# A change to a kernel

A Trainium2 kernel in raw Bass. Each change is traced through the code before it is run; then its result is given, and at the end why.

## The inputs

From the reference program:

~~~python
D_MODEL = 1024
BATCH = 1
SEQ = 256
DEPTH = 1
RET_HEADS = 4
RET_QK_DIM = 128
RET_V_DIM = 256
RET_CHUNK = 128
ROPE_BASE = 10000.0
MOBA_HEADS = 8
MOBA_HEAD_DIM = 128
MOBA_BLOCK = 256
MOBA_TOPK = 3
MOBA_Q_CHUNK = 16
D_FF = 2816
CONV_WIDTH = 3
NORM_EPS = 1e-6
RET_QK = RET_HEADS * RET_QK_DIM
RET_V = RET_HEADS * RET_V_DIM
MOBA_W = MOBA_HEADS * MOBA_HEAD_DIM
IN_SPLITS = (RET_QK, RET_QK, RET_V, RET_V, MOBA_W, MOBA_W, MOBA_W)
D_IN = RET_QK * 2 + RET_V * 2 + MOBA_W * 3
kernel_name = "hybrid_retention_moba_convffn"
_drawn_inputs = setup_inputs
def setup_inputs(seed: int = 0) -> dict:
    key = jax.random.key(seed)
    ks = jax.random.split(key, 18)
    f32 = jnp.float32
    def nrm(k, shape, fan_in):
        return jax.random.normal(k, shape, f32) * (fan_in ** -0.5)
    def gain(k, shape):
        return 1.0 + 0.02 * jax.random.normal(k, shape, f32)
    def small(k, shape):
        return 0.02 * jax.random.normal(k, shape, f32)
    L = DEPTH
    return {
        "x": jax.random.normal(ks[0], (BATCH, SEQ, D_MODEL), f32),
        "attn_norm": gain(ks[1], (L, D_MODEL)),
        "w_in": nrm(ks[2], (L, D_MODEL, D_IN), D_MODEL),
        "ret_norm_gain": gain(ks[3], (L, RET_V)),
        "ret_norm_bias": small(ks[4], (L, RET_V)),
        "moba_q_gain": gain(ks[5], (L, MOBA_HEAD_DIM)),
        "moba_k_gain": gain(ks[6], (L, MOBA_HEAD_DIM)),
        "w_ret_o": nrm(ks[7], (L, RET_V, D_MODEL), RET_V),
        "w_moba_o": nrm(ks[8], (L, MOBA_W, D_MODEL), MOBA_W),
        "w_gate": nrm(ks[9], (L, D_MODEL, 2 * D_MODEL), D_MODEL),
        "b_gate": small(ks[10], (L, 2 * D_MODEL)),
        "w_out": nrm(ks[11], (L, D_MODEL, D_MODEL), D_MODEL),
        "ffn_norm": gain(ks[12], (L, D_MODEL)),
        "w_up": nrm(ks[13], (L, D_MODEL, 2 * D_FF), D_MODEL),
        "conv_w": nrm(ks[14], (L, CONV_WIDTH, 2 * D_FF), CONV_WIDTH),
        "conv_b": small(ks[15], (L, 2 * D_FF)),
        "w_down": nrm(ks[16], (L, D_FF, D_MODEL), D_FF),
    }
def setup_inputs(seed=0):
    import zlib
    import numpy as np
    out = dict(_drawn_inputs(seed))
    spreads = {}
    factors = {'attn_norm': 3.532,
     'ret_norm_gain': 8.0,
     'ret_norm_bias': 8.0,
     'moba_q_gain': 8.0,
     'moba_k_gain': 8.0,
     'b_gate': 8.0,
     'ffn_norm': 12.365,
     'conv_b': 12.013}
    for name, (base, spread) in spreads.items():
        noise = np.random.default_rng([zlib.crc32(name.encode()), seed]).standard_normal(out[name].shape)
        drawn = base * np.exp(spread * noise) if base else spread * noise
        out[name] = __import__('jax').numpy.asarray(drawn.astype(out[name].dtype))
    for name, factor in factors.items():
        out[name] = (out[name] * factor).astype(out[name].dtype)
    return out
~~~

## The kernel

This version passes the check below. Parts that the changes do not touch are left out, as marked.

~~~python
import math
import numpy as np
import concourse.bass as bass
from concourse import mybir
from contextlib import ExitStack
P = 128
SEQ, D = 256, 1024
NT = SEQ // P
KT = D // P
RET_HEADS, RET_QK, RET_V = 4, 128, 256
MOBA_HEADS, HEAD = 8, 128
D_FF = 2816
# ... lines 13 to 37 left out
def unit(name, j):
    return UNITS[name][0] + j
# ... lines 40 to 42 left out
def hybrid_layer(nc, x, x_chan0, x_chan1, x_chan2, x_chan3, weights, gate_bias_in, cols, ident_in, mask_in, rotary_in, decay_in, out):
# ... lines 44 to 50 left out
    with ExitStack() as ctx:
        def sb(name, shape, dt=f32):
            return ctx.enter_context(nc.sbuf_tensor(name, shape, dt))
        def sem(name):
            return ctx.enter_context(nc.semaphore(name))
# ... lines 56 to 59 left out
        a_hi = sb("a_hi", [P, D_FF // P, SEQ], f32r)
        a_lo = sb("a_lo", [P, D_FF // P, SEQ], f32r)
# ... lines 62 to 81 left out
        xs, gain_col = x_head[:, 2 * KT:], x_head[:, 0:KT]
# ... lines 83 to 90 left out
        ret_t = area[:, 0:2048].rearrange("p (k s) -> p k s", k=KT)
        qr_t = area[:, 2048:3072].rearrange("p (h s) -> p h s", h=RET_HEADS)
        kr_t = area[:, 3072:4096].rearrange("p (h s) -> p h s", h=RET_HEADS)
        v_r = [part[:, KT:2 * KT, :].rearrange("p (t h) d -> p t h d", t=NT) for part in (a_hi, a_lo)]
        ret_p = [part[:, 0:6, :].rearrange("p k s -> p (k s)").rearrange("p (h s) -> p h s", h=RET_HEADS)
                 for part in (a_hi, a_lo)]
        qm_t = area[:, 2048:4096].rearrange("p (h s) -> p h s", h=MOBA_HEADS)
        km_t = area[:, 4096:6144].rearrange("p (h s) -> p h s", h=MOBA_HEADS)
        g_t = area[:, 6144:8192].rearrange("p (k s) -> p k s", k=KT)
        v_m = area[:, 6144:8192].rearrange("p (g t d) -> p g t d", g=2, t=NT)
        probs_t = area[:, 2048:5120].rearrange("p (h s) -> p h s", h=MOBA_HEADS)
        PAD = 2
        u_in = area[:, 0:2 * 4 * (PAD + SEQ)].rearrange("p (b m s) -> p b m s", b=2, m=4)
        conv = area[:, 2064:2064 + 2048].rearrange("p (b m s) -> p b m s", b=2, m=4)
        xg_hi, xg_lo = a_hi[:, 0:KT, :], a_lo[:, 0:KT, :]
        square_out = a_hi[:, 2 * KT:2 * KT + 4, :].rearrange("p k s -> p (k s)")
        square_out2 = a_lo[:, 2 * KT:2 * KT + 4, :].rearrange("p k s -> p (k s)")
        discard = a_hi[:, 2 * KT:2 * KT + 4, :].rearrange("p k (i c) -> p (k i) c", c=P)
        prod = conv[:, :, 2:4, :]
        x_tok = xs[:, :].rearrange("p (t d) -> p t d", t=NT)
        x_t = xs[:, :].rearrange("p (k s) -> p k s", k=KT)
        hn_t = area[:, 2048:4096].rearrange("p (k s) -> p k s", k=KT)
# ... lines 113 to 117 left out
        summed_ret = [part.rearrange("p (t d) -> p t d", t=NT) for part in (area[:, 0:1024], ys[:, 0:1024])]
        summed_moba = area[:, 1024:2048].rearrange("p (t d) -> p t d", t=NT)
        gate_dst = {GATE_R0: summed_ret[0], GATE_R1: summed_ret[1], GATE_M0: summed_moba, GATE_M1: summed_moba}
        gate_bias = {GATE_R0: xs[:, 1536:2048], GATE_R1: xs[:, 1536:2048], GATE_M0: ys[:, 1536:2048], GATE_M1: ys[:, 1536:2048]}
# ... lines 122 to 125 left out
        m_hi, m_lo = a_hi[:, 0:KT, :], a_lo[:, 0:KT, :]
# ... lines 127 to 132 left out
        up_planes = [[part.bitcast(u16) for part in parts]
# ... lines 134 to 137 left out
        PAIR = 2 * 3 * P
# ... lines 139 to 141 left out
        planes = [part.bitcast(u16).rearrange("p (t w c) -> p t w c", t=NT, w=2)
                  for part in (area[:, 4096:5120], ys[:, 0:1024], area[:, 4096:5120], area[:, 5120:6144])]
        turned = [part.bitcast(u16).rearrange("p (t w h s) -> p t w h s", t=NT, w=2, h=4)
                  for part in (area[:, 5120:6144], ys[:, 1024:2048], ys[:, 0:1024], xs[:, 0:1024])]
        gate_tok = [area[:, 4096 + 1024 * q:5120 + 1024 * q].rearrange("p (t d) -> p t d", t=NT) for q in range(2)]
        gate_planes = [area[:, 6144 + 1024 * q:7168 + 1024 * q].bitcast(u16).rearrange("p (t w c) -> p t w c", t=NT, w=2)
                       for q in range(2)]
# ... lines 149 to 154 stand in the diff
                       for n, cuts in enumerate(HEAD_CUTS) for q in cuts[:-1]}
        x_chan_loaded = [sem(f"x_chan_loaded{c}") for c in range(len(X_PIECES))]
        xg_hi_ready = sem("xg_hi_ready")
# ... lines 158 to 164 left out
        half_used = sem("half_used")
        bank_read = [sem(f"bank_read{s}") for s in range(2)]
        unit_made = sem("unit_made")
# ... lines 168 to 190 left out
        neg_max_ready = sem("neg_max_ready")
        exp_done = sem("exp_done")
        probs_ready = sem("probs_ready")
# ... lines 194 to 199 stand in the diff
        gate_bias_loaded = [sem(f"gate_bias_loaded{i}") for i in range(len(GATES))]
        merged_planes_ready = sem("merged_planes_ready")
        merged_was_turned = [sem(f"merged_was_turned{i}") for i in range(3)]
# ... lines 203 to 249 left out
        def wait_bank_read(eng, b, j):
            eng.wait_ge(bank_read[b % 2], 2 * (b // 2) + j + 1)
        def block_bank(b, j):
            return bank[2 * (b % 2) + j]
        def value_bank(b, t):
            return (bank[6 + t] if b == V_R0 else block_bank(b, t))[:, :]
# ... lines 256 to 262 left out
        def _(sp):
            def load_quarters(n, q0):
                q1 = q0 + HEAD_CUTS[n][1]
                part = weights[n, 32 * q0:32 * q1, :].rearrange("g (s c) -> (g s) c", c=512 * (q1 - q0))
                sp.dma_start(raw[n][:, 512 * q0:512 * q1], part).then_inc(head_loaded[n, q0], 16)
            def load_x_chan(c, piece):
                k0, k1 = X_PIECES[c]
                a, z = 2 * KT + SEQ * k0 if k0 else 0, 2 * KT + SEQ * k1
# ... lines 271 to 307 left out
            def turn_pairs(g):
                for j in range(2):
                    sp.wait_ge(pair_planes_ready, 2 * g + j + 1)
                    if g:
# ... lines 312 to 318 stand in the diff
                    sp.dma_start(gate_turned[q][:, t].rearrange("p w m s -> p (w m) s"),
                                 gate_planes[q][:, t].rearrange("p w c -> p (w c)"), transpose=True)\
                        .then_inc(gate_was_turned[q][t], 16)
            def turn_ret(t):
# ... lines 323 to 342 left out
            BIAS_LOADS = {TURN_FIRST + 5: 0, 2 * GATE_R0 + 6: 1, 2 * RET_O0 + 8: 2, 2 * GATE_M0 + 11: 3}
# ... lines 344 to 348 left out
            for n in range(2 * SLOTS, UP_LOADS):
# ... lines 350 to 352 left out
                    turn_gates(GATE_TURNS[n])
                if n in RET_TURNS:
                    turn_ret(RET_TURNS[n])
                if n in HEAD_TURNS:
# ... lines 357 to 364 stand in the diff
                if n == LATE_TURN:
                    turn_merged(2)
            def turn_up(b, t):
                sp.wait_ge(up_planes_ready, 2 * b + t + 1)
# ... lines 369 to 389 left out
        def _(pool):
# ... lines 391 to 395 left out
            def inv_sqrt(dst, src, factor, width):
                step(nc.gpsimd.tensor_scalar(dst, src, factor, EPS, ALU.mult, ALU.add))
                return nc.gpsimd.tensor_tensor(dst, dst, neg_half[:, 0:width], ALU.pow)
# ... lines 399 to 424 left out
            def split_ret(t):
                wait_unit_read(pool, unit("ret_out", RET_HEADS - 1))
# ... lines 427 to 430 left out
            for q in range(4):
                pool.wait_ge(sums_qk, 2 * (q + 1))
                inv_sqrt(inv_qk[:, q, :], ss_qk[:, q, :], 1.0 / HEAD, 8).then_inc(inv_qk_ready, 1)
# ... lines 434 to 440 left out
            pool.wait_ge(unit_made, unit("scores1", 3) + 1)
            for g in range(2):
                for j in range(2):
# ... lines 444 to 448 left out
                    part = (ys if g else xs)[:, PAIR * j:PAIR * j + PAIR]
# ... lines 450 to 452 left out
            pool.wait_ge(pairs_joined, 4)
            wait_bank_read(pool, GATE_R1, 1)
            for (k0, k1), piece in zip(X_PIECES, (x_chan0[:, 2 * KT:2 * KT + SEQ], x_chan1, x_chan2, x_chan3)):
                pool.dma_start(xs[:, SEQ * k0:SEQ * k1], piece).then_inc(x_again, 16)
# ... lines 457 to 468 left out
            wait_unit_read(pool, unit("norm_sums", 0))
# ... lines 470 to 486 left out
        def _(pe):
            mm = nc.tensor.matmul
# ... lines 489 to 506 left out
            def value_products(k):
                for b in (V_R0, V_R1):
# ... lines 509 to 525 left out
                    if kk == 3:
                        ins.then_inc(half_used, 1)
            def token_block(b, s=(h_hi, h_lo), between=None):
                for h in range(2):
# ... lines 530 to 535 left out
                    token_half([block_bank(b, t) for t in range(NT)], n, range(4 * h, 4 * h + 4), h == 0, h == 1, s)\
                        .then_inc(half_used, 1)
# ... lines 538 to 548 left out
            def channel_half(banks, n, slot, r_hi, r_lo, h, first_bank_done=None):
                hi, lo = (w.rearrange("p (k c) -> p k c", k=4) for w in w_parts(n, slot))
                for m in range(4):
                    o = banks[m // 2][:, SEQ * (m % 2):SEQ * (m % 2) + SEQ]
                    for kk in range(4):
# ... lines 554 to 557 left out
                        ins = mm(o, s_lo, r_hi[:, k, :], start=False, stop=(k == KT - 1 and m % 2 == 1))
# ... lines 559 to 561 left out
            def channel_block(b, r_hi, r_lo):
                for h in range(2):
# ... lines 564 to 567 left out
                    channel_half([block_bank(b, 0), block_bank(b, 1)], n, n % SLOTS, r_hi, r_lo, h)\
                        .then_inc(half_used, 1)
            def transposes(name, j, pieces):
                o = start_unit(name, j)
                for c, piece in enumerate(pieces):
                    ins = nc.tensor.transpose(o[:, P * c:P * c + P], piece, ident[:, :])
                ins.then_inc(unit_made, 1)
# ... lines 575 to 577 left out
            def keep_warm(count):
                for _ in range(count):
                    ins = mm(bank[7][:, :].rearrange("p (b c) -> p b c", b=4), zeros, zeros_4, start=True, stop=True)
                return ins
            keep_warm(WARM_UP).then_inc(warm_done, 1)
            def inv_rows():
# ... lines 584 to 586 left out
                for t in range(NT):
                    ins = mm(o[:, P * t:P * t + P], inv_x[:, t:t + 1].broadcast_to([P, P]), ident[:, :],
                             start=(t == 0), stop=(t == NT - 1))
                ins.then_inc(unit_made, 1)
            def tail_ret_scores():
                for h in range(RET_HEADS):
# ... lines 593 to 596 left out
                    mm(o[:, 0:SEQ], kr_t[:, h, 0:P], qr_t[:, h, :], start=True, stop=False)
                    mm(o[:, SEQ:SEQ + P], kr_t[:, h, P:SEQ], qr_t[:, h, P:SEQ], start=False, stop=True)\
                        .then_inc(unit_made, 1)
            def split_product(o, stationary, moving, start, stop):
                (s_hi, s_lo), (m_hi, m_lo) = stationary, moving
                mm(o, s_hi, m_hi, start=start, stop=False)
                mm(o, s_hi, m_lo, start=False, stop=False)
                return mm(o, s_lo, m_hi, start=False, stop=stop)
            def tail_ret_out():
                wait_bank_read(pe, V_R0, 1)
                wait_bank_read(pe, V_R1, 1)
                for h in range(RET_HEADS):
                    pe.wait_ge(ret_p_split, h + 1)
                    o = start_unit("ret_out", h)
                    v0, v1 = ([part[:, t, h, :] for part in v_r] for t in range(NT))
                    p0, p1, p2 = ([part[:, h, P * c:P * c + P] for part in ret_p] for c in range(3))
                    split_product(o[:, 0:RET_V], p0, v0, True, False)
                    split_product(o[:, RET_V:2 * RET_V], p1, v0, False, False)
                    split_product(o[:, RET_V:2 * RET_V], p2, v1, False, True).then_inc(unit_made, 1)
            def tail_scores(g):
                for j in range(4):
# ... lines 618 to 620 left out
                        pe.wait_ge(keys_scaled, 2 * g + 2)
                    o = start_unit(f"scores{g}", j)
                    mm(o[:, 0:P], qm_t[:, h, 0:P], km_t[:, h, 0:P], start=True, stop=False)
                    mm(o[:, P:P + SEQ], qm_t[:, h, P:SEQ], km_t[:, h, :], start=False, stop=True)\
# ... lines 625 to 630 stand in the diff
                for j in range(2):
# ... lines 632 to 639 stand in the diff
            for k in range(KT):
                value_products(k)
                if k == 6:
                    inv_rows()
# ... lines 644 to 653 left out
            token_block(V_M0)
            token_block(V_M1)
            tail_scores(0)
            token_block(GATE_R0)
            tail_scores(1)
            pe.wait_ge(ret_split, 4)
            token_block(RET_O0, (a_hi, a_lo))
            token_block(GATE_M0)
            token_block(GATE_R1, between=lambda: tail_moba_out(0))
            token_block(RET_O1, (a_hi, a_lo), between=lambda: tail_moba_out(1))
            wait_unit_read(pe, unit("moba_out1", 1))
            token_block(MOBA_O0, (a_hi[:, KT:2 * KT], a_lo[:, KT:2 * KT]))
            token_block(GATE_M1)
            wait_bank_free(MOBA_O1)
            for t in range(NT):
                for h in range(2):
                    n = 2 * MOBA_O1 + h
                    pe.wait_ge(lo_ready, n + 1)
                    ins = one_tile(block_bank(MOBA_O1, t)[:, :], n, t, h, [part[:, KT:2 * KT, :] for part in (a_hi, a_lo)])
                    if t == 1:
                        ins.then_inc(half_used, 1)
                    elif h == 1:
                        ins.then_inc(late_tile_summed, 1)
            for q in range(4):
# ... lines 678 to 682 left out
                elif c == 0:
                    pe.wait_ge(merged_split, 2)
                    wait_unit_read(pe, unit("merged_t1", 0))
                banks = [block_bank(OUT0 + c, 0), block_bank(OUT0 + c, 1)]
                channel_half(banks, n, n % SLOTS, m_hi, m_lo, h, out_summed if h else None).then_inc(half_used, 1)
# ... lines 688 to 690 left out
            def norm_sums():
# ... lines 692 to 694 left out
                for t in range(NT):
                    ins = mm(o[:, t:t + 1], square_sum[:, P * t:P * t + P], ones[:, 0:1], start=(t == 0), stop=(t == NT - 1))
                ins.then_inc(unit_made, 1)
            for h in range(2):
# ... lines 699 to 701 left out
                for t in range(NT):
                    if h == 0:
                        wait_bank_read(pe, OUT0, t)
                    ins = one_tile(block_bank(UP0, t)[:, :], n, t, h, (h_hi, h_lo))
                    if t == 1:
                        ins.then_inc(half_used, 1)
# ... lines 708 to 710 left out
            def up_tile(n, slot, jj, free, t, h):
                if t == 0:
                    pe.wait_ge(lo_ready, n + 1)
                if h == 0:
                    pe.wait_ge(bank_read[jj], free)
# ... lines 716 to 723 left out
                if t == 1:
                    ins.then_inc(half_used, 1)
# ... lines 726 to 734 left out
            for j in range(DOWN_HALVES):
# ... lines 736 to 740 left out
                if last:
                    for t, first, end in OUT_PIECES:
# ... lines 743 to 745 left out
                        if alone:
                            pe.wait_ge(bank_read[0], UP0 + UP_BLOCKS + 1)
                        o = bank[c0 // 256][:, 0:256] if alone else bank[4 + 2 * t + c][:, c0:c1]
                        for kk in range(2):
                            s_hi, s_lo = (a[:, 2 * j + kk, P * t:P * t + P] for a in (a_hi, a_lo))
                            mm(o, s_hi, hi[:, kk, c, c0:c1], start=(alone and kk == 0), stop=False)
                            mm(o, s_hi, lo[:, kk, c, c0:c1], start=False, stop=False)
                            ins = mm(o, s_lo, hi[:, kk, c, c0:c1], start=False, stop=(kk == 1))
                        ins.then_inc(piece_summed, 1)
                    break
                for kk, t in [(kk, t) for kk in range(2) for t in range(NT)]:
                    k = 2 * j + kk
                    s_hi, s_lo = (a[:, k, P * t:P * t + P] for a in (a_hi, a_lo))
                    for c in range(2):
                        mm(bank[4 + 2 * t + c][:, :], s_hi, hi[:, kk, c, :], start=(k == 0), stop=False)
                        mm(bank[4 + 2 * t + c][:, :], s_hi, lo[:, kk, c, :], start=False, stop=False)
                    for c in range(2):
                        ins = mm(bank[4 + 2 * t + c][:, :], s_lo, hi[:, kk, c, :], start=False,
                                 stop=(c == 1 and t == 1 and kk == 1 and j == DOWN_HALVES - 2))
                ins.then_inc(half_used, 1)
        @block.scalar
        def _(act):
            A = nc.scalar.activation
            nc.scalar.preload_act_table(ACT.Square)
            def split(n, r=None, count=None):
                r = n % SLOTS if r is None else r
                act.wait_ge(raw_loaded[r], 16 * (n // SLOTS + 1) if count is None else count)
                if not isinstance(n, int) or n >= SLOTS:
                    act.wait_ge(half_used, n - (SLOTS - 1))
                A(w_parts(n, r)[0], raw[r][:, :], ACT.Copy).then_inc(hi_ready, 1)
            def split_quarter(n, q):
# ... lines 777 to 779 left out
                A(w_parts(n)[0][:, c], raw[n][:, c], ACT.Copy).then_inc(piece_hi, 1)
            def xg_high(k):
                A(xg_hi[:, k, :], x_t[:, k, :], ACT.Identity, scale=gain_col[:, k:k + 1]).then_inc(xg_hi_ready, 1)
            for c, (k0, k1) in enumerate(X_PIECES):
                act.wait_ge(x_chan_loaded[c], 16)
                for k in range(k0, k1):
                    xg_high(k)
                    for b in (V_R0, V_R1):
                        split_quarter(2 * (k // 4) + b, k % 4)
                    if k == 5:
# ... lines 790 to 799 stand in the diff
                    act.wait_ge(inv_x_ready, t + 1)
                    h = 2 * (b - V_R0)
                    A(v_r[0][:, t, h:h + 2, :], value_bank(b, t).rearrange("p (h d) -> p h d", h=2), ACT.Identity,
                      scale=inv_x[:, t:t + 1]).then_inc(v_hi_ready, 1)
            def ret_probs_high():
                for h in range(RET_HEADS):
                    wait_unit_read(act, unit("ret_scores", h))
                    A(ret_p[0][:, h, :], ret_probs[:, h, :], ACT.Copy).then_inc(ret_p_hi_ready, 1)
            def h_high():
                for kh in range(2):
# ... lines 810 to 812 left out
                    else:
                        wait_unit_read(act, unit("inv_row", 0))
                    A(h_hi[:, k, :], hn_t[:, k, :], ACT.Copy).then_inc(h_hi_ready, 1)
            def join_words(dst, turned):
                return A(dst.bitcast(u16).rearrange("p h (s w) -> p w h s", w=2), turned, ACT.Copy)
            def scale_keys(g):
                act.wait_ge(gains_ready, 1)
                for t in range(NT):
                    act.wait_ge(heads_joined, 2 * JOIN_ORDER.index(2 + g) + t + 1)
                    part = km_t[:, 4 * g:4 * g + 4, P * t:P * t + P]
                    A(part, part, ACT.Identity, scale=col[:, COL_K_GAIN:COL_K_GAIN + 1]).then_inc(keys_scaled, 1)
            def silu_gates(b):
                act.wait_ge(half_used, 2 * b + 2)
                for t in range(NT):
                    A(gate_tok[b - G_R0][:, t], block_bank(b, t)[:, :], ACT.Silu).then_inc(bank_read[b % 2], 1)
            def square_heads(b):
                act.wait_ge(half_used, 2 * b + 2)
                if b > Q_M0:
                    act.wait_ge(sums_qk, 2 * (b - Q_M0))
                for t in range(NT):
                    for h in range(4):
                        ins = A(discard[:, 4 * t + h, :], block_bank(b, t)[:, HEAD * h:HEAD * h + HEAD], ACT.Square,
                                accum_out=ss_qk[:, b - Q_M0, 4 * t + h:4 * t + h + 1])
                    ins.then_inc(sums_qk, 1)
            def sigmoid_gates(b):
                for t in range(NT):
                    wait_bank_read(act, b, t)
                    A(gate_dst[b][:, t], gate_dst[b][:, t], ACT.Sigmoid).then_inc(gates_ready, 1)
# ... lines 841 to 846 left out
            def ret_scale():
                act.wait_ge(ret_joined, NT)
                for k in range(KT):
                    ins = A(ret_t[:, k, :], ret_t[:, k, :], ACT.Identity,
# ... lines 851 to 854 left out
            def ret_high(g):
                for j in range(2 * g, 2 * g + 2):
                    act.wait_ge(ret_gated, j + 1)
                    A(a_hi[:, 2 * j:2 * j + 2, :], ret_t[:, 2 * j:2 * j + 2, :], ACT.Copy).then_inc(ret_hi_ready, 1)
            def exps(g):
                act.wait_ge(neg_max_ready, g + 1)
                for j in range(4):
                    for c, (lo_c, hi_c) in enumerate(((0, P), (P, P + SEQ))):
                        i = 8 * g + 2 * j + c
# ... lines 864 to 871 stand in the diff
                    A(a_hi[:, k:k + 2, :], ubank(u)[:, :].rearrange("p (m s) -> p m s", m=2), ACT.Copy)\
                        .then_inc(attn_hi_ready, 1)
            def merged_join(i):
                act.wait_ge(merged_was_turned[i], 16)
                dst = merged[:, :, P * i:P * i + P] if i < 2 else merged_late
                join_words(dst, merged_turned[i % 2].rearrange("p (w k s) -> p w k s", w=2, s=P)).then_inc(merged_joined, 1)
            def merged_first_high():
                act.wait_ge(merged_joined, NT)
                A(m_hi[:, 0:4, :], merged, ACT.Copy).then_inc(merged_hi_ready, 1)
            def merged_late_high(t):
                if t == 0:
                    act.wait_ge(merged_joined, 3)
                    part = merged_late
                else:
                    u = unit("merged_t1", 0)
                    act.wait_ge(unit_made, u + 1)
                    part = ubank(u)[:, :].rearrange("p (k s) -> p k s", k=4)
                A(m_hi[:, 4:8, P * t:P * t + P], part, ACT.Copy).then_inc(merged_hi_ready, 1)
            def h2_high(i):
                wait_bank_read(act, OUT0 + i // 2, i % 2)
                for k in (2 * i, 2 * i + 1):
                    A(h_hi[:, k, :], x_t[:, k, :], ACT.Identity, scale=col[:, COL_GAIN2 + k:COL_GAIN2 + k + 1])\
                        .then_inc(h2_hi_ready, 1)
                if i == 0:
                    wait_unit_read(act, unit("merged_t1", 0))
                A(squares[:, i].rearrange("p (k s) -> p k s", k=2), x_t[:, 2 * i:2 * i + 2, :], ACT.Square)\
                    .then_inc(squares_ready, 1)
            def up_tok_read(b, t):
                if t == 0:
                    act.wait_ge(up_summed, b + 1)
                else:
                    act.wait_ge(half_used, 2 * (UP0 + b) + 2)
# ... lines 904 to 907 left out
                A(y_tok[:, t, 0:512], block_bank(UP0 + b, t)[:, :], ACT.Identity, scale=inv_x2[:, t:t + 1])\
                    .then_inc(bank_read[b % 2], 1)
            first = {
                V_R1: lambda: (ret_values_high(V_R0), ret_values_high(V_R1)),
                G_R0: lambda: silu_gates(G_R0), G_R1: lambda: silu_gates(G_R1),
# ... lines 913 to 920 stand in the diff
                V_M0: lambda: (ret_high(0), ret_high(1)), V_M1: lambda: (scale_keys(1), exps(0)),
                GATE_R0: lambda: sigmoid_gates(GATE_R0), GATE_M0: lambda: sigmoid_gates(GATE_M0),
                GATE_R1: lambda: sigmoid_gates(GATE_R1),
            }
            for b in range(OUT0):
                first.get(b, lambda: None)()
# ... lines 927 to 932 stand in the diff
                    merged_join(1)
                    merged_first_high()
                if b == K_M0:
                    ret_join()
# ... lines 937 to 943 stand in the diff
            merged_late_high(1)
            split(2 * UP0)
            split(2 * UP0 + 1)
# ... lines 947 to 953 left out
            def up_join(b):
                if b >= 2:
                    act.wait_ge(prod_ready, b - 1)
                for t in range(NT):
                    act.wait_ge(up_was_turned[b % 2][t], 16 * (b // 2 + 1))
                    A(u_in[:, b % 2, :, PAD + P * t:PAD + P * t + P].bitcast(u16).rearrange("p m (s w) -> p w m s", w=2),
                      up_turned[b % 2][t].rearrange("p (w m s) -> p w m s", w=2, m=4), ACT.Copy).then_inc(up_in_ready, 1)
            def up_scale(b):
# ... lines 962 to 964 left out
                for j in range(2):
                    for m in (2 * j, 2 * j + 1):
                        c = COL_CONV + 16 * b + 4 * m
                        ins = A(conv[:, b % 2, m, :], u_in[:, b % 2, m, PAD:PAD + SEQ], ACT.Identity,
                                scale=col[:, c + 2:c + 3], bias=col[:, c + 3:c + 4])
                    ins.then_inc(up_scaled, 1)
            def up_silu(b):
                act.wait_ge(conv_gate_done, b + 1)
                A(conv[:, b % 2, 0:2, :], conv[:, b % 2, 0:2, :], ACT.Silu).then_inc(silu_done, 1)
            def up_high(b):
                act.wait_ge(prod_ready, b + 1)
                A(a_hi[:, 2 * b:2 * b + 2, :], prod[:, b % 2, :, :], ACT.Copy).then_inc(a_hi_ready, 1)
# ... lines 977 to 996 left out
            for g in range(4):
                act.wait_ge(x_was_turned[g], 16)
                for t in range(NT):
                    A(x_tok[:, t, SEQ * g:SEQ * g + SEQ].bitcast(u16).rearrange("p (k s w) -> p w k s", k=2, w=2),
                      x_turned[g].rearrange("p (w k t s) -> p w k t s", w=2, k=2, t=NT)[:, :, :, t, :], ACT.Copy)\
                        .then_inc(x_joined, 1)
        @block.vector
        def _(dve):
            tt = nc.vector.tensor_tensor
# ... lines 1006 to 1012 left out
            def split(n, r=None):
# ... lines 1014 to 1016 left out
                tt(lo, raw[r][:, :], hi.bitcast(f32), ALU.subtract).then_inc(lo_ready, 1)
# ... lines 1018 to 1023 left out
            def xg_low(k):
                dve.wait_ge(xg_hi_ready, k + 1)
                stt(out=xg_lo[:, k, :], in0=x_t[:, k, :], scalar=gain_col[:, k:k + 1], in1=xg_hi[:, k, :].bitcast(f32),
                    op0=ALU.mult, op1=ALU.subtract).then_inc(xg_lo_ready, 1)
            def scale_tables():
                u = unit("inv_row", 0)
                dve.wait_ge(unit_made, u + 1)
# ... lines 1031 to 1042 left out
            def h_low():
                for kh in range(2):
                    k = slice(4 * kh, 4 * kh + 4)
                    dve.wait_ge(h_hi_ready, kh + 1)
                    tt(h_lo[:, k, :], hn_t[:, k, :], h_hi[:, k, :].bitcast(f32), ALU.subtract).then_inc(h_ready, 1)
# ... lines 1048 to 1060 left out
            def rotate(b):
                dve.wait_ge(half_used, 2 * b + 2)
# ... lines 1063 to 1065 left out
                for j in range(2):
                    ps = block_bank(b, j)[:, :].rearrange("p (h s) -> p h s", h=2)
# ... lines 1068 to 1070 left out
                    tt(tmp[half:P], ps[0:half], spread(sin_t, 0, half), ALU.mult).then_inc(bank_read[b % 2], 1)
            def rotate_sums(b):
                for j in range(2):
                    wait_bank_read(dve, b, j)
                    dst = rotated(b)[:, 2 * j:2 * j + 2, :]
                    tt(dst, dst, sine_parts(j), ALU.add).then_inc(rot_ready, 1)
                dve.wait_ge(rot_ready, 2 * (b - Q_R) + 2)
            def decays():
                dve.wait_ge(tables_loaded, 48)
                for h in range(RET_HEADS):
                    u = unit("ret_scores", h)
                    dve.wait_ge(unit_made, u + 1)
# ... lines 1083 to 1089 left out
            def ret_values_low(b):
                for t in range(NT):
                    dve.wait_ge(v_hi_ready, 2 * (b - V_R0) + t + 1)
                    h = 2 * (b - V_R0)
                    stt(out=v_r[1][:, t, h:h + 2, :], in0=value_bank(b, t).rearrange("p (h d) -> p h d", h=2),
                        scalar=inv_x[:, t:t + 1], in1=v_r[0][:, t, h:h + 2, :].bitcast(f32),
                        op0=ALU.mult, op1=ALU.subtract).then_inc(bank_read[b % 2], 1)
            def group_stats():
                for h in range(RET_HEADS):
                    dve.wait_ge(unit_made, unit("ret_out", h) + 1)
# ... lines 1100 to 1116 left out
            def qk_norm(b):
# ... lines 1118 to 1121 left out
                for t in range(NT):
                    tt(qn[:, q % 2, t].rearrange("p (h d) -> p h d", h=4),
                       block_bank(b, t)[:, :].rearrange("p (h d) -> p h d", h=4),
                       inv_qk[:, q, 4 * t:4 * t + 4].unsqueeze(2).broadcast_to([P, 4, HEAD]), ALU.mult)\
                        .then_inc(bank_read[b % 2], 1)
            def join_heads(q):
# ... lines 1128 to 1133 left out
                for t in range(NT):
                    dst = (qm_t if q < 2 else km_t)[:, 4 * (q % 2):4 * (q % 2) + 4, P * t:P * t + P]
                    nc.vector.tensor_copy(dst.bitcast(u16).rearrange("p h (s w) -> p w h s", w=2), turned[q][:, t])\
                        .then_inc(heads_joined, 1)
            def join_gates(q):
                for t in range(NT):
                    dve.wait_ge(gate_was_turned[q][t], 16)
                for t in range(NT):
                    dst = g_t[:, 4 * q:4 * q + 4, P * t:P * t + P]
                    nc.vector.tensor_copy(dst.bitcast(u16).rearrange("p m (s w) -> p w m s", w=2), gate_turned[q][:, t])\
                        .then_inc(gates_joined, 1)
            def ret_gate(g):
                dve.wait_ge(gates_joined, 4)
                for j in range(2 * g, 2 * g + 2):
                    dve.wait_ge(ret_affine, j + 1)
                    k = slice(2 * j, 2 * j + 2)
                    tt(ret_t[:, k, :], ret_t[:, k, :], g_t[:, k, :], ALU.mult).then_inc(ret_gated, 1)
            def ret_low(g):
                for j in range(2 * g, 2 * g + 2):
                    k = slice(2 * j, 2 * j + 2)
                    dve.wait_ge(ret_hi_ready, j + 1)
                    tt(a_lo[:, k, :], ret_t[:, k, :], a_hi[:, k, :].bitcast(f32), ALU.subtract).then_inc(ret_split, 1)
            def masked_max(g):
                if g == 0:
                    dve.wait_ge(planes_ready, 8)
                dve.wait_ge(heads_joined, 8)
                for j in range(4):
                    u = unit(f"scores{g}", j)
                    dve.wait_ge(unit_made, u + 1)
                    for c, (lo_c, hi_c) in enumerate(((0, P), (P, P + SEQ))):
                        i = 8 * g + 2 * j + c
                        ins = nc.vector.tensor_tensor_reduce(
                            out=probs[g][:, j, lo_c:hi_c], in0=ubank(u)[:, lo_c:hi_c],
                            in1=mask[:, 2 * P - (hi_c - lo_c):2 * P], scale=1.0, scalar=MASKED,
                            op0=ALU.add, op1=ALU.max, accum_out=row_max[:, i:i + 1])
                    ins.then_inc(unit_read[u % 4], 1)
                wait_unit_read(dve, unit(f"scores{g}", 3))
                ts(neg_max[:, 8 * g:8 * g + 8], row_max[:, 8 * g:8 * g + 8], -QK_SCALE, None, ALU.mult)\
                    .then_inc(neg_max_ready, 1)
            def normalise_probs(g):
                dve.wait_ge(exp_done, g + 1)
                step(nc.vector.reciprocal(inv_sum[:, 8 * g:8 * g + 8], row_sum[:, 8 * g:8 * g + 8]))
                for j in range(4):
                    for c, (lo_c, hi_c) in enumerate(((0, P), (P, P + SEQ))):
# ... lines 1178 to 1181 left out
            def join_pairs(g):
                for j in (1, 0):
                    dve.wait_ge(pair_was_turned[g][j], 16)
                    if j == 0:
                        dve.wait_ge(pairs_joined, 2 * g + 1)
                    nc.vector.tensor_copy(
                        probs_t[:, 4 * g + 2 * j:4 * g + 2 * j + 2, :].bitcast(u16)
# ... lines 1189 to 1196 stand in the diff
                    tt(a_lo[:, k, :], ubank(u)[:, :].rearrange("p (m s) -> p m s", m=2), a_hi[:, k, :].bitcast(f32),
                       ALU.subtract).then_inc(unit_read[u % 4], 1)
            def add_gate_bias(b):
                dve.wait_ge(gate_bias_loaded[GATES.index(b)], 16)
                dve.wait_ge(half_used, 2 * b + 2)
                if b == GATE_R1:
                    dve.wait_ge(pair_planes_ready, 4)
                if b == GATE_M1:
                    dve.wait_ge(merged_ready, NT)
                for t in range(NT):
                    tt(gate_dst[b][:, t], block_bank(b, t)[:, :], gate_bias[b], ALU.add).then_inc(bank_read[b % 2], 1)
            def gate_ret(b):
                c = 0 if b == RET_O0 else 1
                dve.wait_ge(half_used, 2 * b + 2)
                dve.wait_ge(gates_ready, 2 * GATES.index((GATE_R0, GATE_R1)[c]) + 2)
                for t in range(NT):
                    tt(summed_ret[c][:, t], block_bank(b, t)[:, :], summed_ret[c][:, t], ALU.mult)\
                        .then_inc(bank_read[b % 2], 1)
                wait_bank_read(dve, b, 1)
            def gate_moba(b, t):
# ... lines 1217 to 1219 left out
                else:
                    dve.wait_ge(half_used, 2 * b + 2)
                dve.wait_ge(gates_ready, 2 * GATES.index((GATE_M0, GATE_M1)[c]) + 2)
                tt(summed_moba[:, t], block_bank(b, t)[:, :], summed_moba[:, t], ALU.mult).then_inc(bank_read[b % 2], 1)
                wait_bank_read(dve, b, t)
                tt(summed_ret[c][:, t], summed_ret[c][:, t], summed_moba[:, t], ALU.add).then_inc(merged_ready, 1)
            def merged_first_low():
                dve.wait_ge(merged_hi_ready, 1)
                tt(m_lo[:, 0:4, :], merged, m_hi[:, 0:4, :].bitcast(f32), ALU.subtract).then_inc(merged_split, 1)
            def merged_late_low(t):
                u = unit("merged_t1", 0)
                dve.wait_ge(merged_hi_ready, t + 2)
                part = ubank(u)[:, :].rearrange("p (k s) -> p k s", k=4) if t else merged_late
                done_sem = unit_read[u % 4] if t else merged_split
                tt(m_lo[:, 4:8, P * t:P * t + P], part, m_hi[:, 4:8, P * t:P * t + P].bitcast(f32), ALU.subtract)\
                    .then_inc(done_sem, 1)
            def residual(i):
# ... lines 1237 to 1239 left out
                else:
                    dve.wait_ge(half_used, 2 * OUT0 + 3 + c)
# ... lines 1242 to 1244 left out
                tt(x_t[:, k, :], block_bank(OUT0 + c, j)[:, :].rearrange("p (k s) -> p k s", k=2), x_t[:, k, :], ALU.add)\
                    .then_inc(bank_read[c], 1)
            def h2_low(i):
                for k in (2 * i, 2 * i + 1):
                    dve.wait_ge(h2_hi_ready, k + 1)
                    stt(out=h_lo[:, k, :], in0=x_t[:, k, :], scalar=col[:, COL_GAIN2 + k:COL_GAIN2 + k + 1],
                        in1=h_hi[:, k, :].bitcast(f32), op0=ALU.mult, op1=ALU.subtract).then_inc(h2_split, 1)
            def sum_squares():
                dve.wait_ge(squares_ready, 4)
                dve.wait_ge(first_squares_summed, 2)
                step(tt(square_sum, square_sum, squares[:, 3], ALU.add))
                tt(square_sum[:, 0:SEQ], square_sum[:, 0:SEQ], square_sum[:, SEQ:2 * SEQ], ALU.add).then_inc(square_sum_ready, 1)
            def mean_square():
                u = unit("norm_sums", 0)
                dve.wait_ge(unit_made, u + 1)
                ts(inv_x2[:, :], ubank(u)[:, 0:NT], 1.0 / D, EPS, ALU.mult, ALU.add).then_inc(unit_read[u % 4], 1)
            first = {
                V_R1: lambda: (ret_values_low(V_R0), ret_values_low(V_R1)),
# ... lines 1263 to 1272 stand in the diff
            second = {
                V_R0: lambda: (scale_tables(), normalise()), V_R1: h_low,
                G_R0: ret_probs_low,
                G_R1: group_norm,
# ... lines 1277 to 1297 stand in the diff
                    join_heads(1)
                if b == Q_R:
                    rotate_sums(Q_R)
            merged_late_low(0)
# ... lines 1302 to 1320 left out
            def up_conv(b):
                jj = b % 2
                for j in range(2):
                    dve.wait_ge(up_scaled, 2 * b + j + 1)
                    for tap in (1, 0):
                        for i in range(2):
                            m = 2 * j + i
                            c = COL_CONV + 16 * b + 4 * m + tap
                            ins = stt(out=conv[:, jj, m, :], in0=u_in[:, jj, m, tap:tap + SEQ],
# ... lines 1330 to 1336 left out
                tt(prod[:, jj, :, :], conv[:, jj, 0:2, :], prod[:, jj, :, :], ALU.mult).then_inc(prod_ready, 1)
            def up_low(b):
                dve.wait_ge(a_hi_ready, b + 1)
                tt(a_lo[:, 2 * b:2 * b + 2, :], prod[:, b % 2, :, :], a_hi[:, 2 * b:2 * b + 2, :].bitcast(f32), ALU.subtract)\
# ... lines 1341 to 1354 left out
            dve.wait_ge(half_used, HALVES - 1)
            tt(x_tok[:, 1, 512:D], bank[7][:, :], x_tok[:, 1, 512:D], ALU.add).then_inc(last_columns_added, 1)
            dve.wait_ge(last_columns_added, 1)
            for q, (t, c0, c1) in enumerate(OUT_PIECES):
                dve.wait_ge(piece_summed, q + 1)
                total = bank[4 + 2 * t + c0 // 512][:, :] if c1 - c0 == 512 else bank[c0 // 256 - 2][:, 0:256]
                tt(y_tok[:, t, c0:c1], total, x_tok[:, t, c0:c1], ALU.add).then_inc(out_ready, 1)
# ... lines 1362 to 1366 left out
def _pack_weights(w_in, w_gate, w_ret_o, w_moba_o, w_out, w_up, w_down):
    halves = []
    cut = [slice(BLOCK_COLS * i, BLOCK_COLS * (i + 1)) for i in range(12)]
    v0, v1 = (_block_halves(w_in, cut[i]) for i in (2, 3))
# ... lines 1371 to 1431 left out
~~~

## The check

Each version is built for the chip and then run in the instruction-level simulator with its race detector on. The run must end, and the outputs must be finite and agree with the reference within bounds. A version can fail by a data race, a semaphore race, a deadlock, NaN or inf, wrong values, a read of memory that it has not written, or a refusal by the build. The simulator fills memory that was never written with NaN and refuses most reads of bytes that still belong to an earlier tile.

## Change 1, to the kernel above

~~~diff
--- before.py
+++ after.py
@@ -149,6 +149,9 @@
         gate_turned = [part.bitcast(u16).rearrange("p (t w m s) -> p t w m s", t=NT, w=2, m=4)
                        for part in (area[:, 2048:3072], xs[:, 1024:2048])]
         JOIN_ORDER = (0, 2, 3, 1)
+        v0_parts = [[part[:, k:k + 2, :].rearrange("p k (i d) -> p (k i) d", i=2) for part in (a_hi, a_lo)]
+                    for k in (2 * KT + 4, KT + 2)]
+        p0_parts = [[part[:, k:k + 4, :] for part in (a_hi, a_lo)] for k in (KT + 4, 2 * KT)]
         bank = [ctx.enter_context(nc.psum_tensor(f"bank{i}", [P, 512], f32)) for i in range(8)]
         raw_loaded = [sem(f"raw_loaded{r}") for r in range(SLOTS)]
         head_loaded = {(n, q): raw_loaded[n] if q == cuts[-2] else sem(f"head_loaded{n}{q}")
@@ -194,6 +197,9 @@
         pair_planes_ready = sem("pair_planes_ready")
         pair_was_turned = [[sem(f"pair_was_turned{g}{j}") for j in range(2)] for g in range(2)]
         pairs_joined = sem("pairs_joined")
+        v0_hi_ready = sem("v0_hi_ready")
+        p0_hi_ready = sem("p0_hi_ready")
+        p0_split = sem("p0_split")
         attn_hi_ready = sem("attn_hi_ready")
         merged_ready = sem("merged_ready")
         gates_ready = sem("gates_ready")
@@ -312,7 +318,7 @@
                         sp.wait_ge(pair_was_turned[0][0], 16)
                     sp.dma_start(pair_turned[g][j].bitcast(u16).rearrange("p (b s) -> p b s", s=P),
                                  pair_planes[g][j].bitcast(u16), transpose=True).then_inc(pair_was_turned[g][j], 16)
-            LAST_TURN = 2 * RET_O0 + 9
+            PAIR_TURNS = {2 * GATE_R0 + 7: 0, 2 * RET_O0 + 7: 1}
             def turn_gates(q):
                 for t in range(NT):
                     sp.wait_ge(gate_planes_ready, 2 * q + t + 1)
@@ -357,8 +363,8 @@
                     turn_heads(HEAD_TURNS[n])
                 if n in BIAS_LOADS:
                     load_gate_bias(BIAS_LOADS[n])
-                if n in (LAST_TURN - 2, LAST_TURN):
-                    turn_pairs(1 - (LAST_TURN - n) // 2)
+                if n in PAIR_TURNS:
+                    turn_pairs(PAIR_TURNS[n])
                 if n == MERGED_TURNS:
                     turn_merged(0)
                     turn_merged(1)
@@ -625,6 +631,7 @@
                         .then_inc(unit_made, 1)
             def tail_moba_out(g):
                 pe.wait_ge(pairs_joined, 2 * g + 2)
+                pe.wait_ge(p0_split, g + 1)
                 if g == 0:
                     wait_bank_read(pe, V_M0, 1)
                     wait_bank_read(pe, V_M1, 1)
@@ -632,8 +639,9 @@
                     o = start_unit(f"moba_out{g}", j)
                     for i in range(2):
                         h = 4 * g + 2 * j + i
-                        v0, v1 = (v_m[:, g, t, HEAD * (h % 4):HEAD * (h % 4) + HEAD] for t in range(NT))
-                        mm(o[:, SEQ * i:SEQ * i + SEQ], v0, probs_t[:, h, 0:SEQ], start=(i == 0), stop=False)
+                        v1 = v_m[:, g, 1, HEAD * (h % 4):HEAD * (h % 4) + HEAD]
+                        split_product(o[:, SEQ * i:SEQ * i + SEQ], [part[:, h % 4, :] for part in v0_parts[g]],
+                                      [part[:, h % 4, :] for part in p0_parts[g]], i == 0, False)
                         ins = mm(o[:, SEQ * i + P:SEQ * i + SEQ], v1, probs_t[:, h, SEQ:SEQ + P],
                                  start=False, stop=(i == 1))
                     ins.then_inc(unit_made, 1)
@@ -790,10 +798,15 @@
                         for t, scratch in enumerate((square_out, square_out2)):
                             act.wait_ge(x_loaded[t], 16)
                             A(scratch, y_tok[:, t, :], ACT.Square, accum_out=ss_x[:, t:t + 1]).then_inc(sums_x[t], 1)
-            def copy_block(b, dst):
-                for t in range(NT):
-                    act.wait_ge(half_used, 2 * b + 2)
-                    A(dst(t), block_bank(b, t)[:, :], ACT.Copy).then_inc(bank_read[b % 2], 1)
+            def attn_values(b):
+                g = b - V_M0
+                act.wait_ge(half_used, 2 * b + 2)
+                ps = block_bank(b, 0)[:, :].rearrange("p (h d) -> p h d", h=4)
+                A(v0_parts[g][0][:, :, :], ps, ACT.Copy).then_inc(v0_hi_ready, 1)
+                A(v_m[:, g, 1, :], block_bank(b, 1)[:, :], ACT.Copy).then_inc(bank_read[b % 2], 1)
+            def probs_high(g):
+                act.wait_ge(pairs_joined, 2 * g + 2)
+                A(p0_parts[g][0], probs_t[:, 4 * g:4 * g + 4, 0:SEQ], ACT.Copy).then_inc(p0_hi_ready, 1)
             def ret_values_high(b):
                 for t in range(NT):
                     act.wait_ge(half_used, b + 3)
@@ -864,8 +877,8 @@
                         ins = A(probs[g][:, j, lo_c:hi_c], probs[g][:, j, lo_c:hi_c], ACT.Exp, scale=QK_SCALE,
                                 bias=neg_max[:, i:i + 1], accum_out=row_sum[:, i:i + 1])
                 ins.then_inc(exp_done, 1)
-            def attn_read(g):
-                for j in range(2):
+            def attn_read(*pieces):
+                for g, j in pieces:
                     u = unit(f"moba_out{g}", j)
                     k = KT + 4 * g + 2 * j
                     act.wait_ge(unit_made, u + 1)
@@ -913,8 +926,8 @@
                 Q_M0: lambda: square_heads(Q_M0),
                 Q_M1: lambda: square_heads(Q_M1), K_M0: lambda: square_heads(K_M0),
                 K_M1: lambda: square_heads(K_M1),
-                V_M1: lambda: copy_block(V_M1, lambda t: v_m[:, 1, t, :]),
-                GATE_R0: lambda: exps(1), GATE_R1: lambda: attn_read(0), RET_O1: lambda: attn_read(1),
+                V_M1: lambda: attn_values(V_M1),
+                GATE_R0: lambda: exps(1), GATE_R1: lambda: attn_read((0, 0)), RET_O1: lambda: attn_read((0, 1), (1, 0), (1, 1)),
             }
             second = {
                 V_R1: h_high, G_R0: ret_probs_high,
@@ -927,6 +940,8 @@
                 split(2 * b + 4)
                 second.get(b, lambda: None)()
                 split(2 * b + 5)
+                if b in (RET_O0, GATE_M0):
+                    probs_high(b - RET_O0)
                 if b == GATE_M1:
                     sigmoid_gates(GATE_M1)
                     merged_join(0)
@@ -937,7 +952,7 @@
                 if b == K_M1:
                     ret_scale()
                 if b == V_M0:
-                    copy_block(V_M0, lambda t: v_m[:, 0, t, :])
+                    attn_values(V_M0)
                     scale_keys(0)
             merged_join(2)
             merged_late_high(0)
@@ -1189,8 +1204,16 @@
                         .rearrange("p h (s w) -> p w h s", w=2),
                         pair_turned[g][j].bitcast(u16).rearrange("p (w h s) -> p w h s", w=2, h=2))\
                         .then_inc(pairs_joined, 1)
-            def attn_low(g):
-                for j in range(2):
+            def attn_values_low(g):
+                ps = block_bank(V_M0 + g, 0)[:, :].rearrange("p (h d) -> p h d", h=4)
+                dve.wait_ge(v0_hi_ready, g + 1)
+                tt(v0_parts[g][1], ps, v0_parts[g][0].bitcast(f32), ALU.subtract).then_inc(bank_read[g], 1)
+            def probs_low(g):
+                dve.wait_ge(p0_hi_ready, g + 1)
+                tt(p0_parts[g][1], probs_t[:, 4 * g:4 * g + 4, 0:SEQ], p0_parts[g][0].bitcast(f32), ALU.subtract)\
+                    .then_inc(p0_split, 1)
+            def attn_low(*pieces):
+                for g, j in pieces:
                     u = unit(f"moba_out{g}", j)
                     k = slice(KT + 4 * g + 2 * j, KT + 4 * g + 2 * j + 2)
                     dve.wait_ge(attn_hi_ready, 2 * g + j + 1)
@@ -1263,10 +1286,10 @@
                 Q_R: lambda: rotate(Q_R), K_R: lambda: (rotate(K_R), rotate_sums(K_R)),
                 G_R0: decays, G_R1: group_stats,
                 K_M1: lambda: join_heads(0), V_M0: lambda: (ret_gate(0), ret_gate(1)),
-                V_M1: lambda: masked_max(0), GATE_R0: lambda: (add_gate_bias(GATE_R0), masked_max(1)),
-                RET_O0: lambda: gate_ret(RET_O0), GATE_M0: lambda: add_gate_bias(GATE_M0),
-                GATE_R1: lambda: (attn_low(0), add_gate_bias(GATE_R1)),
-                RET_O1: lambda: (attn_low(1), gate_ret(RET_O1)),
+                V_M1: lambda: (masked_max(0), attn_values_low(1)), GATE_R0: lambda: (add_gate_bias(GATE_R0), masked_max(1)),
+                RET_O0: lambda: gate_ret(RET_O0), GATE_M0: lambda: (probs_low(0), add_gate_bias(GATE_M0)),
+                GATE_R1: lambda: (attn_low((0, 0)), add_gate_bias(GATE_R1)),
+                RET_O1: lambda: (attn_low((0, 1), (1, 0), (1, 1)), gate_ret(RET_O1)),
                 MOBA_O0: lambda: (gate_moba(MOBA_O0, 0), gate_moba(MOBA_O0, 1)),
                 MOBA_O1: lambda: (gate_moba(MOBA_O1, 0), gate_moba(MOBA_O1, 1)),
             }
@@ -1277,21 +1300,22 @@
                 Q_M0: lambda: qk_norm(Q_M0), Q_M1: lambda: qk_norm(Q_M1), K_M0: lambda: qk_norm(K_M0),
                 K_M1: lambda: qk_norm(K_M1), V_M0: lambda: join_heads(2),
                 V_M1: lambda: normalise_probs(0), GATE_R0: lambda: normalise_probs(1),
-                GATE_M1: lambda: add_gate_bias(GATE_M1),
+                GATE_R1: lambda: probs_low(1), GATE_M1: lambda: add_gate_bias(GATE_M1),
             }
             for b in range(OUT0):
                 first.get(b, lambda: None)()
                 split(2 * b + 4)
                 second.get(b, lambda: None)()
                 split(2 * b + 5)
-                if b in (RET_O0, GATE_M0):
-                    join_pairs(b - RET_O0)
+                if b in (GATE_R0, RET_O0):
+                    join_pairs(b - GATE_R0)
                 if b == GATE_M1:
                     merged_first_low()
                 if b == G_R1:
                     join_gates(0)
                     join_gates(1)
                 if b == V_M0:
+                    attn_values_low(0)
                     join_heads(3)
                     ret_low(0)
                     ret_low(1)
~~~

### Trace

1. The diff, in order.
- Views: `v0_parts[0]` is planes 20:22 and `v0_parts[1]` planes 10:12 of `a_hi`/`a_lo`. `p0_parts[0]` is planes 12:16 and `p0_parts[1]` planes 16:20.
- Semaphores: `v0_hi_ready`, `p0_hi_ready` and `p0_split` are added.
- SP: the pair turns move to n = 2*GATE_R0+7 and 2*RET_O0+7.
- PE: `tail_moba_out` waits on `p0_split` and takes a three-product split for token tile 0 from the new planes. Tile 1 still uses `v_m` and `probs_t`.
- ACT: `copy_block` becomes `attn_values`. `probs_high` is added after RET_O0 and GATE_M0. `attn_read` takes pieces: (0,0) at GATE_R1, the other three at RET_O1.
- DVE: `attn_values_low` and `probs_low` are added, `attn_low` takes pieces, and `join_pairs` moves one block earlier.

2. View shapes. `a_hi` has D_FF // P = 22 planes of 256. The slice [20:22] ends exactly at 22. Two planes with (i d), i=2, give four heads of 128, so `part[:, h % 4, :]` is [128, 128]. `p0_parts` gives [128, 256] per head. The output is 256 columns of a 512-column bank. All parts are f32r, written by ACT Copy or a DVE subtract from one PSUM input, or from SBUF. These are legal operands.

3. Does the pair move stall? DVE reaches `join_pairs(0)` after `normalise_probs(1)` and both splits of GATE_R0. In the printed DVE order `masked_max(1)` precedes it, having waited for every scores1 unit, so `qm_t` and `km_t` are no longer read when `probs_t` is written. `probs_high(0)` waits `pairs_joined >= 2` at the end of RET_O0, met by the GATE_R0 join. `probs_high(1)` waits for 4, met by the RET_O0 join. `probs_low(0)` stands in the first part of GATE_M0 and `probs_low(1)` in the second part of GATE_R1. PE needs them in GATE_R1 and RET_O1 respectively. No cycle shows in the printed lines. The full SP waits are left out.

4. Bank counts for V_M0 and V_M1. The old code gave two ACT increments per block. Now ACT's copy of bank j=1 gives one, and `attn_values_low` gives the other on `bank_read[g]`. The `bank_read[b % 2]` rule needs V_M0 even. The printed uses imply consecutive blocks: V_R0, V_R1, Q_R, K_R, G_R0, G_R1, four Q/K blocks, then V_M0 = 10 and V_M1 = 11, so g equals b % 2. The total is two. Either engine may increment first, so a wait for only the first increment would be ambiguous. `tail_moba_out(0)` waits with j = 1, the full total. The waits inside `token_block` are left out. ACT's read of bank j=0 precedes DVE's increment through `v0_hi_ready`, so the total covers both readers.

5. Who held the new planes before? `discard` occupies `a_hi` planes 16:20. `square_heads` is over before `probs_high(1)` on the same engine, with completion carried through `sums_qk`, `inv_qk_ready` and the later joins. `v_r` holds planes 8:16 for `tail_ret_out`. That call is in the left-out PE lines, but `ret_high`, which precedes `attn_values(V_M1)` on ACT, needs `ret_gated`, which derives from the ret_out results. The first writes to the planes close.

6. Who overwrites the new planes afterwards? `attn_read` and `attn_low` use k = KT + 4*g + 2*j:
- (0,0): planes 8:10, outside every new view.
- (0,1): planes 10:12, exactly `v0_parts[1]`.
- (1,0): planes 12:14, `p0_parts[0]`, heads 0 and 1.
- (1,1): planes 14:16, `p0_parts[0]`, heads 2 and 3.

For (1,0), ACT waits for `unit_made` to pass moba_out1 unit 0. The Trainium skill's TensorE page states that MATMULs start and complete in program order, so all of moba_out0's reads of `p0_parts[0]` are over. (1,1) closes the same way.

7. Does anything hold (0,1) until moba_out1 has read `v0_parts[1]`? The readers are PE's `split_product(... v0_parts[g] ...)` with g = 1, for h = 4..7: h % 4 = 0, 1 read plane 10 and h % 4 = 2, 3 read plane 11. They run in `token_block(RET_O1, ..., between=lambda: tail_moba_out(1))`. The ACT writer is the first piece of `RET_O1: lambda: attn_read((0, 1), (1, 0), (1, 1))`. Its gate is `act.wait_ge(unit_made, u + 1)` with u = `unit("moba_out0", 1)`. That increment comes from tail_moba_out(0), inside GATE_R1. It says nothing of moba_out1, whose two units raise `unit_made` later.

8. Could an earlier ACT wait supply the order? Before this piece ACT runs `split(2*GATE_R1+4)`, `sigmoid_gates(GATE_R1)` and `split(2*GATE_R1+5)`. The SLOTS definition is left out, but head loads 0..3 stand in `raw[n]` and `w_parts(n)` together, so there are at least four slots. With four, the last split waits `half_used >= 2*GATE_R1+5-3 = 2*GATE_R1+2`, the end of GATE_R1. More slots would wait for less. `sigmoid_gates` waits for DVE's bank reads, which need that same count. So ACT is held only to the end of GATE_R1, and every RET_O1 instruction on PE may still be ahead. Wherever `between` sits inside `token_block` (lines left out), moba_out1 belongs to RET_O1 and follows that point.

9. Could the reverse chain help, PE waiting on data that orders the accesses? PE waits `pairs_joined >= 4` and `p0_split >= 2`. The second comes from DVE's `probs_low(1)` in the second part of GATE_R1. It orders PE after DVE, not ACT's plane-10 write after PE. `start_unit` waits for older readers of its bank; that too gives ACT no wait on moba_out1. Nothing printed orders the pair.

10. The low half. `attn_low((0, 1), ...)` waits `attn_hi_ready >= 2*0+1+1 = 2`, which ACT's early write supplies. It then writes `a_lo[:, 10:12]`, which is `v0_parts[1][1]`, also read by moba_out1. That is a second unordered pair. The old code had no such conflict because its moba_out1 read only `v_m` and `probs_t`.

11. Likely timing. ACT can reach the copy near the end of GATE_R1, while PE still has moba_out1 ahead, possibly after a whole half of RET_O1. Attention output of group 0 would then replace group 1's values, so the numbers would be wrong too. The unordered overlap in SBUF is met by the race detector first.

12. Weighing. Shapes, bank totals, the earlier pair join and the `p0_parts` reuse all close on printed lines. The reuse of planes 10:12 does not: the (0,1) write waits for the moba_out0 unit, while moba_out1 still reads those planes. The missing order holds on every schedule. The forecast is a data race on `a_hi[:, 10:12]` between the ACT copy and PE's moba_out1 matmuls, with its twin in `a_lo` from DVE.

Verdict before the run: it fails with a data race (chance of passing: 5 in 100).

### Result

The version failed with a data race.

~~~text
RaceCondition: Single-core race (core 0)
READ(a_hi) without proper synchronization with prior op WRITE(a_hi) which is Activation instruction #152, but this READ is only synchronized with Activation instructions through #148.
Prior Instruction I-2815 : ACT Activation wait:S[unit_made]>=19 out=[dt.float32r@a_hi_set+2560:[[5632, 128], [1, 512]]] in=[dt.float32@bank6_set:[[512, 128], [1, 512]], 0, 1, 0] func=ActivationFunctionType.Copy  update:S[attn_hi_ready]++1
Current Instruction I-1639 :  PE Matmult wait:S[unit_read3]>=4 out=[dt.float32@bank7_set:[[512, 128], [1, 256]]] in=[dt.float32r@a_hi_set+4096:[[5632, 128], [1, 256]], dt.float32r@a_hi_set+2560:[[5632, 128], [1, 128]]] start_tensor_calc=True stop_tensor_calc=False tile_size=(128, 128) tile_position=(0, 0) 
~~~

## Trying a fix

Step 7 names this pair: ACT's I-2815, gated by `unit_made>=19`, writes `a_hi_set+2560` (plane 10), which PE's I-1639 still has to read as its stationary operand. A repair must hold ACT until moba_out1's second unit; the low half of step 10 follows through `attn_hi_ready`.

~~~diff
--- before.py
+++ after.py
@@ -928,5 +928,6 @@
                 K_M1: lambda: square_heads(K_M1),
                 V_M1: lambda: attn_values(V_M1),
-                GATE_R0: lambda: exps(1), GATE_R1: lambda: attn_read((0, 0)), RET_O1: lambda: attn_read((0, 1), (1, 0), (1, 1)),
+                GATE_R0: lambda: exps(1), GATE_R1: lambda: attn_read((0, 0)),
+                RET_O1: lambda: (act.wait_ge(unit_made, unit("moba_out1", 1) + 1), attn_read((0, 1), (1, 0), (1, 1))),
             }
             second = {
~~~

Unit 1 of moba_out1 is the last reader of planes 10:12, so both overwrites now follow it, and the order and counts of `attn_hi_ready` stay. The new risk is a deadlock, but ACT already waited for that unit within this block, and the printed waits of moba_out1 need nothing that ACT or DVE does in RET_O1. A reuse of the new planes in left-out lines could still show a second fault; that risk looks small. Chance of passing: 87 in 100.

The patched version passed the check.

The run confirms that the added wait ends the race and brings no deadlock; the patched version was not run on a chip. It cures the fault: the (0, 1) copy writes plane 10, which unit 0 reads, and plane 11, which unit 1 reads, so in this layout it must follow both units. Piece (1, 0) now waits for unit 1 too, because it follows (0, 1) on ACT, though moba_out1 does not read its planes 12:14. "A repair must hold ACT" is too strict: by the printed lines, with `p0_parts[0]` on planes 10:14 and `v0_parts[1]` on planes 14:16 the waits already in `attn_read` would order these writes; that layout was not run. "Last reader of planes 10:12" is false: MOBA_O0 later reads `a_hi[:, KT:2 * KT]`; unit 1 is the last reader of the old values.

## Why change 1 failed

The rule follows from the code: a wait for the unit that produced a piece orders nothing against a later unit that still reads the piece's destination.

Before the change, `GATE_R1: lambda: attn_read(0)` wrote these planes behind the same kind of gate, but moba_out1 then read only `v_m` and `probs_t`, which lie in `area`.

A chip could compute wrong values: the code lets attention output replace values that PE still needs, and the Trainium skill's overview calls engines independent unless a semaphore orders them.

The trace in hindsight. The forecast was right. Step 7 decided it, steps 8 and 9 ruled out other printed waits, and the message agrees in the planes and the engines.

Step 8 infers at least four slots because SLOTS is left out. Steps 4 and 9 rest partly on the bodies of `token_block` and `start_unit`, also left out, and step 3 on left-out SP waits. Step 12 is therefore too strong where it says that the bank totals and the earlier pair join close on printed lines. Step 11's timing is a guess, though the message lists the write as the prior operation.

Step 10's `a_lo` twin is the second fault named. The failing run does not report it, and the patched version does not have it, since DVE waits behind the held ACT write. The patched version's pass also settles the doubts of steps 3 and 4 for the simulator.

To carry over. When new operands are placed in planes that a later output overwrites, compare each output piece's planes with every remaining reader of them. For each such pair, find the wait that puts the write after the read.
